# A change to a kernel

A Trainium2 kernel in raw Bass. Each change is traced through the code before it is run; then its result is given, and at the end why.

## The inputs

From the reference program:

~~~python
D_MODEL = 1024
BATCH = 1
SEQ = 512
DEPTH = 2
HEAD_DIM_ATTN = 64
N_HEADS_SB = 8
N_HEADS_DIL = 8
WIDTH_SB = N_HEADS_SB * HEAD_DIM_ATTN
WIDTH_DIL = N_HEADS_DIL * HEAD_DIM_ATTN
ATTN_WIDTH = WIDTH_SB + WIDTH_DIL
DIL_CONFIGS = ((128, 1), (512, 4), (2048, 16))
Q_BLOCK = 128
NUM_BUCKETS = 32
MAX_DISTANCE = 2048
N_HEADS_MLSTM = 8
HEAD_DIM_MLSTM = D_MODEL // N_HEADS_MLSTM
MLSTM_WIDTH = N_HEADS_MLSTM * HEAD_DIM_MLSTM
MLSTM_CHUNK = 128
CONV_WIDTH = 4
FORGET_BIAS_LO = 3.0
FORGET_BIAS_HI = 6.0
D_FF = 2816
N_EVEN = (DEPTH + 1) // 2
N_ODD = DEPTH // 2
EPS = 1e-6
RMS_EPS = 1e-6
LN_EPS = 1e-5
MIX_WIDTH = D_MODEL
POOL_WIDTH = MIX_WIDTH // 2
POOL_WINDOWS = (2, 4, 8, 16)
POOL_GROUPS = len(POOL_WINDOWS)
POOL_GROUP_DIM = POOL_WIDTH // POOL_GROUPS
SSM_WIDTH = MIX_WIDTH - POOL_WIDTH
SSM_GROUP_DIM = 16
SSM_GROUPS = SSM_WIDTH // SSM_GROUP_DIM
SSM_STATE = 64
DT_MIN = 0.001
DT_MAX = 0.1
CONV_CHANNELS = D_MODEL
CONV_KERNEL = 31
N_EVEN_2 = (DEPTH + 1) // 2
def setup_inputs(seed=0):
    out = dict(first_inputs(seed))
    for name, value in second_inputs(seed + 1).items():
        if name != "x":
            out[name + "_2"] = value
    return out
def setup_inputs(seed=0):
    import zlib
    import numpy as np
    out = dict(_drawn_inputs(seed))
    spreads = {}
    factors = {'mlstm_head_g': 21.919,
     'even_norm_2': 3.741,
     'pool_scale_2': 7.115,
     'ssm_log_dt_2': 41.688,
     'ssm_a_re_2': 64.0,
     'ssm_a_im_2': 37.752,
     'ssm_b_re_2': 55.376,
     'ssm_b_im_2': 50.432,
     'ssm_c_re_2': 54.648,
     'ssm_c_im_2': 51.72,
     'odd_norm_2': 4.361,
     'conv_b_2': 22.722,
     'conv_ln_g_2': 18.569,
     'conv_ln_b_2': 51.012}
    for name, (base, spread) in spreads.items():
        noise = np.random.default_rng([zlib.crc32(name.encode()), seed]).standard_normal(out[name].shape)
        drawn = base * np.exp(spread * noise) if base else spread * noise
        out[name] = jnp.asarray(drawn.astype(out[name].dtype))
    for name, factor in factors.items():
        out[name] = (out[name] * factor).astype(out[name].dtype)
    return out
~~~

## The kernel

This version passes the check below. Parts that the changes do not touch are left out, as marked.

~~~python
from contextlib import ExitStack
import numpy as np
import concourse.bass as bass
from concourse import mybir
F32 = mybir.dt.float32
F32R = mybir.dt.float32r
ALU = mybir.AluOpType
ACT = mybir.ActivationFunctionType
AX = mybir.AxisListType
P = 128
T = 512
D = 1024
KD = D // P
FF = 2816
KF = FF // P
DN = (8, 8, 6)
NB_BUCKETS = 32
RING = 4
SLOT = KD * P
HEADS = 8
EPS_RMS = 1e-6
EPS_LN = 1e-5
CONV_K = 31
PAD = CONV_K - 1
MCONV_K = 4
NSTATE_T = 16
TWO_PI = 6.2831845
ROUND = 12582912.0
NEG = -1e30
STRIP_W = 5 * P
OFF = (0, 512, 896, 1152)
PACKED = 1280
SECTIONS = []
for _name, _kinds in (("ffn0", "f"), ("attn", "a"), ("ffn1", "f"), ("ffn2", "f"), ("mlstm", "m"),
                      ("ffn3", "f"), ("even", "e"), ("odd", "o")):
    SECTIONS += {
        "f": [(_name + ".gu", 2 * KF), (_name + ".dn", len(DN) * KD)],
        "a": [("attn.qk", 16), ("attn.v", 8), ("attn.out", 8)],
        "m": [("mlstm.qk", 16), ("mlstm.v", 8), ("mlstm.o", 8), ("mlstm.out", 8)],
        "e": [("even.in", 16), ("even.glu", 4), ("even.out", 8)],
        "o": [("odd.in", 24), ("odd.out", 8)],
    }[_kinds]
BLK, TILE = {}, {}
_b = _t = 0
for _name, _n in SECTIONS:
    BLK[_name], TILE[_name] = _b, _t
    _b += _n
    _t += KD if _name.endswith(("dn", "glu")) else _n
NBLK = dict(SECTIONS)
BLOCKS = _b
SPLIT = {}
# ... lines 52 to 56 left out
TNO = {}
# ... lines 58 to 61 left out
NORMS = ["ffn0.pre", "ffn0.post", "attn.pre", "attn.post", "ffn1.pre", "ffn1.post", "ffn2.pre", "ffn2.post",
         "mlstm.pre", "mlstm.post", "ffn3.pre", "ffn3.post", "even.pre", "odd.pre", "odd.ln", "final"]
ACC = {n: i for i, n in enumerate(n for n in NORMS if n != "odd.ln")}
ACC_STEPS = KD + 1
PRE = [n for n in NORMS if not n.endswith(("post", "ln"))]
UPD = ["ffn0", "attn", "ffn1", "ffn2", "mlstm", "ffn3", "even", "odd"]
VEC = {}
# ... lines 69 to 72 left out
    VEC[_name] = _c
    _c += _n
NVEC = _c
GCOL = {"ffn0.pre": 0, "ffn0.post": 8, "attn.pre": 16, "attn.post": 24, "ffn1.pre": 32, "ffn1.post": 40,
        "ffn2.pre": 48, "ffn2.post": 56, "mlstm.pre": 64, "mlstm.post": 72, "ffn3.pre": 80, "ffn3.post": 88,
        "even.pre": VEC["even_norm"], "odd.pre": VEC["odd_norm"], "final": VEC["final_norm"]}
C_ID, C_TRI, C_ONE, C_INV = 0, P, 2 * P, 3 * P
NCONST = C_INV + 64
def skewed(scratch):
    w = HEADS * STRIP_W
    return bass.AP(tensor=scratch.tensor, offset=scratch.offset + P - 1,
                   ap=[[w - 1, P], [STRIP_W, HEADS], [1, T]])
def build(nc, x_in, weights, vecs, consts, rel_bias, buckets, w_gates, pool_w, bst, cst, scratch, out):
    ctx = ExitStack()
    with ctx:
        def sem(name):
            return ctx.enter_context(nc.semaphore(name))
        def chunks(ap, n=None):
            return ap.rearrange("p (a n) -> p a n", n=n or T)
        def at(buf, i):
            return buf[:, bass.ds(i, 1), :].rearrange("p a n -> p (a n)")
        base = (nc.sbuf_base + 31) // 32 * 32
        X, XH, XL, HF, MIX = 0, 4096, 8192, 12288, 16384
        RAW = MIX + 24576
        WH, WL = RAW + RING * SLOT, RAW + RING * SLOT + 2 * SLOT
        REST = WL + 2 * SLOT
        def place(name, col, cols, dtype=F32):
            return nc.alloc_sbuf_tensor_at(name + "_sb", [P, cols], dtype, offset=base + 4 * col)
# ... lines 101 to 116 left out
        def sb(name, cols):
            rest[0] += cols
            return place(name, rest[0] - cols, cols)
        cst_sb = sb("consts", NCONST)
        vec = sb("vecs", (NVEC + 7) // 8 * 8)[:, 0:NVEC]
        rstd = sb("rstd", T)
# ... lines 123 to 134 left out
        def region(start, n):
            return mix[:, start:start + n]
# ... lines 137 to 145 left out
        zin = chunks(region(4096, 8 * T))
        cosT = chunks(region(8192, 16 * T))
        sinT = chunks(region(16384, 16 * T))
        gpad = region(0, KD * (T + PAD)).rearrange("p (a n) -> p a n", n=T + PAD)
        cc = chunks(region(4608, KD * T))
        zz = chunks(region(8704, KD * T))
        banks = ctx.enter_context(nc.psum_tensor("banks", [P, 8, T], F32))
        lin = [banks[:, i, :] for i in range(4)]
        ps_n = banks[:, 7, :]
        w_loaded = [sem(f"w_loaded{i}") for i in range(RING)]
        blocks_done = sem("blocks_done")
        tiles_freed = sem("tiles_freed")
        gate_act = sem("gate_act")
        in_loaded = sem("in_loaded")
        squares = sem("squares")
        sumsq_ready = sem("sumsq_ready")
        acc_ready = sem("acc_ready")
        branch_sq = sem("branch_sq")
        gate_scaled = sem("gate_scaled")
        up_scaled = sem("up_scaled")
        g_mul = sem("g_mul")
        std_ready = sem("std_ready")
        rstd_ready = sem("rstd_ready")
        xn_ready = sem("xn_ready")
        scaled = sem("scaled")
        x_ready = sem("x_ready")
        prep = sem("prep")
        prep_act = sem("prep_act")
        prep_pe = sem("prep_pe")
        prep_pool = sem("prep_pool")
        strip_line = sem("strip_line")
        strip_out = sem("strip_out")
        strip_in = sem("strip_in")
        out_done = sem("out_done")
        pool_turn = sem("pool_turn")
        tab = sem("tab")
        w_hi = sem("w_hi")
        w_split = sem("w_split")
        t_ready = sem("t_ready")
        hi_ready = sem("hi_ready")
        h_hi = sem("h_hi")
        h_lo = sem("h_lo")
        a_oh = sem("a_oh")
# ... lines 189 to 254 left out
        o_conv = sem("o_conv")
# ... lines 256 to 259 left out
        o_v = sem("o_v")
# ... lines 261 to 275 left out
        POSTS = ["ffn0", "attn", "ffn1", "ffn2", "mlstm", "ffn3"]
        FREE0 = 4
        def g_of(name, c):
            col = GCOL[name] + c
            return vec[:, col:col + 1]
        def high_part(act, name, s, k=0):
            if isinstance(k, int) and BLK[name] + k + s + 2 >= BLOCKS:
                return
            act.wait_ge(w_loaded[(s + 2) % RING], 16 * (BLK[name] // RING + (s + 2) // RING + 1) + 4 * k)
            act.wait_ge(blocks_done, BLK[name] + s + 1 + k)
            act.activation(wh[:, s % 2, :], raw[:, (s + 2) % RING, :], ACT.Copy).then_inc(w_hi, 1)
        def low_part(pool, name, s, k=0):
            if isinstance(k, int) and BLK[name] + k + s + 2 >= BLOCKS:
                return
            pool.wait_ge(w_hi, BLK[name] + s + 3 + k)
            pool.tensor_tensor(wl[:, s % 2, :], raw[:, (s + 2) % RING, :], wh_f[:, s % 2, :],
                               ALU.subtract).then_inc(w_split, 1)
        def first_parts(eng, low):
            for s in range(2):
                if low:
                    eng.wait_ge(w_hi, s + 1)
                    eng.tensor_tensor(wl[:, s, :], raw[:, s, :], wh_f[:, s, :], ALU.subtract).then_inc(w_split, 1)
                else:
                    eng.wait_ge(w_loaded[s], 16)
                    eng.activation(wh[:, s, :], raw[:, s, :], ACT.Copy).then_inc(w_hi, 1)
        def low_parts(pool, name):
            with pool.Fori(0, NBLK[name] // 4) as i:
                for s in range(4):
                    low_part(pool, name, s, 4 * i)
        def split_high(act, key, n=KD, src=None, order=None):
            for j in range(n):
                c = order[j] if order else j
                act.wait_ge(t_ready, TNO[key] + j + 1)
                act.activation(xh[:, c, :], (hf if src is None else src)[:, c, :], ACT.Copy).then_inc(hi_ready, 1)
        def split_low(pool, key, n=KD, src=None, order=None):
            for j in range(n):
                c = order[j] if order else j
                pool.wait_ge(hi_ready, SPLIT[key] + j + 1)
                pool.tensor_tensor(xl[:, c, :], (hf if src is None else src)[:, c, :], xh_f[:, c, :],
                                   ALU.subtract).then_inc(xn_ready, 1)
        DT, XR, PHI, R_, EM, SER, MASK, E1, SI, S2, CO, NR, NI, KRE, KIM, DEN, TA, TB = range(0, 288, 16)
        NMX, LSUM, RL = 288, 296, 304
        def col(c, n=16):
            return small[:, c:c + n]
# ... lines 320 to 323 left out
        LB = NB_BUCKETS + 1
        def prep_tensor(pe):
            pe.wait_ge(prep, 2)
            for hh in range(HEADS):
                if hh >= 2:
                    pe.wait_ge(prep_act, hh - 1)
                for half in range(2):
                    last = pe.matmul(banks[:, 2 * (hh % 2) + half, 0:320], rb8[0:LB, hh, :],
                                     bk[0:LB, 320 * half:320 * half + 320], start=True, stop=True)
                last.then_inc(prep_pe, 1)
        def prep_scalar(act):
# ... lines 335 to 339 left out
            act.wait_ge(in_loaded, 48)
            act.activation(std[:, 0:1], vec[:, 0:1], ACT.Copy).then_inc(a_w, 1)
            act.activation(std[:, 1:2], vec[:, 0:1], ACT.Copy).then_inc(a_oev, 1)
            act.activation(std[:, 2:3], vec[:, 0:1], ACT.Copy).then_inc(a_oev2, 1)
            act.activation(std[:, 3:4], vec[:, 0:1], ACT.Copy).then_inc(a_tc, 1)
            act.activation(std[:, 4:5], vec[:, 0:1], ACT.Copy).then_inc(m_ebc, 1)
            act.activation(std[:, 5:6], vec[:, 0:1], ACT.Copy).then_inc(m_sqr, 1)
            act.activation(std[:, 6:7], vec[:, 0:1], ACT.Copy).then_inc(s_buc, 1)
            for hh in range(HEADS):
                act.wait_ge(prep_pe, hh + 1)
                act.activation(lines[:, hh, :].rearrange("p (a n) -> p a n", a=2),
                               banks[:, 2 * (hh % 2):2 * (hh % 2) + 2, 0:320], ACT.Copy).then_inc(prep_act, 1)
            act.wait_ge(prep_act, HEADS)
            act.dma_start(scratch, region(0, HEADS * STRIP_W)).then_inc(strip_out, 16)
            act.activation(col(DT), vec[:, VEC["log_dt"]:VEC["log_dt"] + 16], ACT.Exp).then_inc(prep_exp, 1)
            act.wait_ge(strip_out, 16)
            act.wait_ge(prep_x, 1)
            act.activation(col(E1), col(XR), ACT.Exp).then_inc(prep_exp, 1)
            act.activation(col(SI), col(PHI), ACT.Sin, scale=TWO_PI).then_inc(prep_exp, 1)
            act.activation(col(S2), col(PHI), ACT.Sin, scale=TWO_PI / 2).then_inc(prep_exp, 1)
        def prep_vector(dve):
            chain = [0]
            def link(ins):
                chain[0] += 1
                ins.then_inc(prep, 1)
                dve.wait_ge(prep, chain[0])
            link(dve.memset(rb[NB_BUCKETS:LB, :], 1.0))
            dve.wait_ge(strip_line, 64)
            link(dve.tensor_copy(rb8[0:LB, :, :], rb[0:LB, :].unsqueeze(2).to_broadcast([LB, HEADS, P])))
            dve.memset(eps[:, 0:1], EPS_RMS)
            dve.memset(eps[:, 1:2], EPS_LN)
            dve.memset(negones[:, :], -1.0).then_inc(tiles_freed, FREE0)
            dve.memset(rstd[:, 0:1], 0.0).then_inc(a_sadd, 2)
            dve.memset(rstd[:, 1:2], 0.0).then_inc(m_dm, 1)
            dve.memset(rstd[:, 2:3], 0.0).then_inc(m_p, 1)
            dve.memset(rstd[:, 3:4], 0.0).then_inc(m_dn, 1)
            dve.memset(rstd[:, 4:5], 0.0).then_inc(m_hid, 2)
            dve.memset(rstd[:, 5:6], 0.0).then_inc(s_rot, 2)
            dve.memset(rstd[:, 7:8], 0.0).then_inc(a_t, 2)
            dve.memset(rstd[:, 8:9], 0.0).then_inc(conv_act, 2)
            dve.memset(rstd[:, 11:12], 0.0).then_inc(h_lo, 2)
            dve.memset(rstd[:, 9:10], 0.0).then_inc(s_pr, 1)
            dve.memset(rstd[:, 10:11], 0.0).then_inc(s_ym, 1)
            dve.memset(rstd[:, 6:7], 0.0).then_inc(s_ych, 1)
            dve.wait_ge(in_loaded, 48)
            for c in (8, 40, 56, 88):
                dve.tensor_scalar(vec[:, c:c + 8], vec[:, c:c + 8], 0.5, None, ALU.mult).then_inc(halved, 1)
            dve.wait_ge(halved, 4)
            are, aim = (vec[:, VEC[n]:VEC[n] + 16] for n in ("a_re", "a_im"))
            tt = dve.tensor_tensor
            ts = dve.tensor_scalar
            dve.wait_ge(prep_exp, 1)
            link(tt(col(XR), are, col(DT), ALU.mult))
            link(tt(col(TA), aim, col(DT), ALU.mult))
            link(ts(col(TA), col(TA), float(1 / (2 * np.pi)), None, ALU.mult))
            link(ts(col(TB), col(TA), ROUND, ROUND, ALU.add, ALU.subtract))
            tt(col(PHI), col(TA), col(TB), ALU.subtract).then_inc(prep_x, 1)
            dve.wait_ge(prep_x, 1)
            link(ts(col(TA), col(XR), 0.5, -0.5, ALU.min, ALU.max))
            link(dve.memset(col(SER), 1.0))
            for k in range(9, 1, -1):
                link(dve.scalar_tensor_tensor(col(SER), col(SER), 1.0 / k, col(TA), ALU.mult, ALU.mult))
                link(ts(col(SER), col(SER), 1.0, None, ALU.add))
# ... lines 403 to 428 left out
        def evac(eng, name, n, fn):
            with eng.Fori(0, n // 4) as i:
                for m in range(4):
                    high_part(eng, name, m, 4 * i)
                    fn(i, m).then_inc(tiles_freed, 1)
# ... lines 434 to 441 left out
        def zcols(kb):
            return (banks[:, 0, :], banks[:, 1, 0:384], banks[:, 2, 0:256], banks[:, 2, 256:384])[kb]
        def packed(buf, kb):
            return buf[:, OFF[kb]:OFF[kb] + T - P * kb]
        def two(buf):
            return buf[:, 0:T], buf[:, T:PACKED].rearrange("p (a n) -> p a n", a=2)
        def attention_in_scalar(act):
            for c in range(16):
                high_part(act, "attn.qk", c % 4, c - c % 4)
                act.activation(qkT[:, c, :], lin[c % 4], ACT.Copy,
                               scale=0.125 if c // 4 % 2 == 0 else 1.0).then_inc(tiles_freed, 1)
            for half, dst in enumerate((va, vd)):
                for s in range(4):
                    high_part(act, "attn.v", s, 4 * half)
                for t in range(4):
                    act.activation(dst[:, t, :], lin[t], ACT.Copy).then_inc(tiles_freed, 1)
        def attention_in_vector(dve):
            pass
        def attention_pool(pool):
            low_parts(pool, "attn.qk")
            low_parts(pool, "attn.v")
            pool.wait_ge(tiles_freed, FREE0 + TILE["attn.v"] + 8)
            with pool.Fori(0, 4) as i:
                pool.tensor_copy(qp, at(qkT, i))
# ... lines 466 to 469 left out
                pool.tensor_copy(vdp.rearrange("p (a n) -> p a n", a=4),
                                 vd[:, :, bass.ds(P * i, P)]).then_inc(a_staged, 1)
                for e in range(2):
                    for buf, signal, done, base in ((sp_[e], a_spr, a_sp, 1), (wk[e], a_w, a_wm, 2)):
# ... lines 474 to 486 left out
                    def scores(qb):
                        pe.wait_ge(a_sadd, 4 * u + qb + 1)
                        pe.matmul(banks[:, 3 + qb % 2, 0:P * (qb + 1)], qdp[rows, P * qb:P * (qb + 1)],
                                  kdp[rows, 0:P * (qb + 1)], start=True, stop=True).then_inc(a_s, 1)
                    def turn(qb):
                        pe.wait_ge(a_p, 4 * u + qb + 1)
                        pe.wait_ge(a_tc, 4 * u + qb + 1)
                        for kb in range(qb + 1):
                            last = pe.transpose(banks[:, 5, P * kb:P * (kb + 1)],
                                                ssb[qb % 2][:, P * kb:P * (kb + 1)], ident)
                        last.then_inc(a_t, 1)
# ... lines 498 to 544 left out
                    def exps(qb):
                        act.wait_ge(a_mx, 4 * u + qb + 1)
                        n = P * (qb + 1)
                        act.activation(ssb[qb % 2][:, 0:n], ssb[qb % 2][:, 0:n], ACT.Exp,
                                       bias=small[:, NMX + qb:NMX + qb + 1],
                                       accum_out=small[:, LSUM + qb:LSUM + qb + 1]).then_inc(a_exp, 1)
                    def copy_turned(qb):
                        act.wait_ge(a_t, 4 * u + qb + 3)
                        for kb in range(qb + 1):
                            o = OFF[kb] + P * (qb - kb)
                            last = act.activation(pT[e][:, o:o + P], banks[:, 5, P * kb:P * (kb + 1)], ACT.Copy)
                        last.then_inc(a_tc, 1)
# ... lines 557 to 583 left out
                    def add_bias(qb):
                        n = P * (qb + 1)
                        dve.wait_ge(a_s, 4 * u + qb + 1)
                        dve.wait_ge(a_t, 4 * u + qb + 1)
                        dve.tensor_tensor(ssb[qb % 2][:, 0:n], banks[:, 3 + qb % 2, 0:n],
                                          strip[:, bass.ds(u, 1), T - n:T].rearrange("p a n -> p (a n)"),
                                          ALU.add).then_inc(a_sadd, 1)
                        dve.wait_ge(a_sadd, 4 * u + qb + 3)
                        dve.tensor_reduce(small[:, NMX + qb:NMX + qb + 1], ssb[qb % 2][:, 0:n], AX.X, ALU.max,
                                          negate=True).then_inc(a_mx, 1)
                    def normalise(qb):
                        n = P * (qb + 1)
                        dve.wait_ge(a_exp, 4 * u + qb + 1)
                        dve.reciprocal(small[:, RL + qb:RL + qb + 1],
                                       small[:, LSUM + qb:LSUM + qb + 1]).then_inc(a_rl, 1)
                        dve.wait_ge(a_rl, 4 * u + qb + 1)
                        dve.tensor_scalar(ssb[qb % 2][:, 0:n], ssb[qb % 2][:, 0:n],
                                          small[:, RL + qb:RL + qb + 1], None, ALU.mult).then_inc(a_p, 1)
# ... lines 602 to 633 left out
        def gates_tensor(pe):
            pe.wait_ge(strip_line, 64)
            for g in range(2):
                for k in range(KD):
                    last = pe.matmul(banks[0:HEADS, 4 + g, :], wg[:, 2 * HEADS * k + HEADS * g:
                                                                 2 * HEADS * k + HEADS * (g + 1)],
                                     hf[:, k, :], start=(k == 0), stop=(k == KD - 1))
            last.then_inc(g_pe, 1)
# ... lines 642 to 726 left out
            def link(ins):
                chain[0] += 1
                ins.then_inc(g_chain, 1)
                dve.wait_ge(g_chain, chain[0])
# ... lines 731 to 820 left out
        def tables_pool(pool):
            pool.wait_ge(e_bb, 8)
            pool.iota(iota_t, [[1, T]], base=0, channel_multiplier=0,
                      allow_small_or_imprecise_dtypes=True).then_inc(iota_ready, 1)
# ... lines 825 to 838 left out
        def tables_scalar(act, n):
            act.wait_ge(tab, n + 1)
            act.activation(at(sinT, n), at(sinT, n), ACT.Sin, scale=TWO_PI)
            act.activation(at(cosT, n), at(cosT, n), ACT.Sin, scale=TWO_PI).then_inc(tab_act, 1)
# ... lines 843 to 859 left out
        Y_ORDER = (4, 5, 6, 7, 0, 1, 2, 3)
        def even_tensor(pe):
# ... lines 862 to 866 left out
            def drive(c, j):
                n = 4 * c + j
                rows = slice(32 * j, 32 * j + 32)
                if j == 0:
                    pe.wait_ge(s_staged, c + 1)
                pe.wait_ge(s_buc, n + 1)
                for q in range(2):
                    last = pe.matmul(banks[:, 4 + q, :], bts[q][rows, :], ucs[rows, :], start=True, stop=True)
                last.then_inc(s_bu, 1)
            def read_out(c, j):
                n = 4 * c + j
                rows = slice(32 * j, 32 * j + 32)
                if j == 0:
                    pe.wait_ge(s_ych, c + 1)
                pe.wait_ge(s_pr, n + 2)
                for q, k in enumerate((0, 1, 2, 2)):
                    last = pe.matmul(banks[rows, 6, :], cs[k][:, rows], pr[q], start=(q == 0), stop=(q == 3),
                                     skip_group_check=True)
                last.then_inc(s_ym, 1)
# ... lines 886 to 891 left out
            pe.wait_ge(xn_ready, SPLIT["glu"] + 4)
            pe.wait_ge(tiles_freed, FREE0 + TILE["even.glu"])
            for b in range(4):
                pe.wait_ge(w_split, BLK["even.glu"] + b + 1)
                if b >= 2:
                    pe.wait_ge(tiles_freed, FREE0 + TILE["even.glu"] + 2 * b - 2)
                for vg in range(2):
                    for k in range(4):
# ... lines 900 to 908 left out
            pe.wait_ge(xn_ready, SPLIT["even.y"] + 8)
            pe.wait_ge(tiles_freed, FREE0 + TILE["even.out"])
        def even_scalar(act):
            for lo, dst, func in ((0, uin, ACT.Copy), (8, zin, ACT.Silu)):
# ... lines 913 to 918 left out
            for q in range(2):
                act.activation(bt[q], banks[:, 4 + q, :], ACT.Copy).then_inc(e_btc, 1)
            def take(c, j):
                n = 4 * c + j
                act.wait_ge(s_bu, n + 1)
                act.wait_ge(s_rot, n + 1)
                act.activation(br[j % 2], banks[:, 4, :], ACT.Copy)
                act.activation(bi[j % 2], banks[:, 5, :], ACT.Copy).then_inc(s_buc, 1)
            with act.Fori(0, 4) as c:
                take(c, 0)
# ... lines 929 to 932 left out
            for b in range(4):
                high_part(act, "even.glu", b)
                if b >= 2:
                    act.wait_ge(tiles_freed, FREE0 + TILE["even.glu"] + 2 * b - 2)
                act.activation(sig_e[b % 2], lin[2 * (b % 2) + 1], ACT.Sigmoid).then_inc(e_sig, 1)
            split_high(act, "even.y", order=Y_ORDER)
# ... lines 939 to 941 left out
        def residual(dve, name):
            with dve.Fori(0, 2) as i:
                for m in range(4):
                    dve.wait_ge(blocks_done, BLK[name] + 4 * i + m + 1)
                    dve.tensor_tensor(at(x, 4 * i + m), at(x, 4 * i + m), lin[m], ALU.add).then_inc(tiles_freed, 1)
        def even_vector(dve):
            ts, tt, stt = dve.tensor_scalar, dve.tensor_tensor, dve.scalar_tensor_tensor
            dve.wait_ge(e_loaded, 64)
            def v3(ap):
                return ap.rearrange("p (a n) -> p a n", a=NSTATE_T)
            def gain(c):
                return col(c).unsqueeze(2).to_broadcast([P, NSTATE_T, 32])
# ... lines 954 to 960 left out
            for q in range(2):
                ts(c_neg[q], c_raw[q], -1.0, None, ALU.mult).then_inc(e_bb, 1)
            tables_vector(dve)
            dve.wait_ge(tab_act, NSTATE_T)
# ... lines 965 to 1006 left out
            for b in range(4):
                dve.wait_ge(e_sig, b + 1)
                tt(hf[:, 4 + b, :], lin[2 * (b % 2)], sig_e[b % 2], ALU.mult).then_inc(tiles_freed, 2)
                dve.wait_ge(tiles_freed, FREE0 + TILE["even.glu"] + 2 * b + 2)
                tt(hf[:, 4 + b, :], hf[:, 4 + b, :], zin[:, 4 + b, :], ALU.mult).then_inc(t_ready, 1)
            for g in range(4):
# ... lines 1013 to 1017 left out
        def even_pool(pool):
            pool.wait_ge(xn_ready, SPLIT["even"] + 8)
            for dst, src in ((b_raw[0], bst[0]), (b_raw[1], bst[1]), (c_raw[0], cst[0]), (c_raw[1], cst[1])):
                pool.dma_start(dst, src).then_inc(e_loaded, 16)
            tables_pool(pool)
            low_parts(pool, "even.in")
            pool.wait_ge(e_btc, 2)
            tt = pool.tensor_tensor
            with pool.Fori(0, 4) as c:
                pool.tensor_copy(ucs, at(uin, c))
                for dst, src in ((bts[0], bt[0]), (bts[1], bt[1]), (cs[0], c_raw[0]), (cs[1], c_neg[0]),
                                 (cs[2], c_neg[1])):
                    last = pool.tensor_copy(dst, src[:, bass.ds(P * c, P)])
                last.then_inc(s_staged, 1)
                for j in range(4):
                    n = 4 * c + j
                    co, si = at(cosT, n), at(sinT, n)
                    pool.wait_ge(s_y, n + 1)
                    pool.wait_ge(s_ym, n + 1)
                    tt(pr[0], co, yr, ALU.mult)
                    tt(pr[1], si, yi, ALU.mult)
                    tt(pr[2], si, yr, ALU.mult)
                    tt(pr[3], co, yi, ALU.mult).then_inc(s_pr, 1)
                pool.wait_ge(s_ym, 4 * c + 5)
            split_low(pool, "glu", 4, uin)
            low_parts(pool, "even.glu")
            split_low(pool, "even.y", order=Y_ORDER)
            low_parts(pool, "even.out")
        sig_o = chunks(region(12800, KD * T))
        mean = region(16896, T)
        def odd_tensor(pe):
            for c in range(KD):
                pe.wait_ge(o_conv, c + 1)
                last = pe.matmul(banks[:, 6, :], ones, cc[:, c, :], start=(c == 0), stop=(c == KD - 1))
            last.then_inc(o_sum, 1)
            sumsq_of(pe, squares, 64)
            pe.wait_ge(xn_ready, SPLIT["odd.y"] + 8)
            pe.wait_ge(tiles_freed, FREE0 + TILE["odd.out"])
        def odd_scalar(act):
            with act.Fori(0, 4) as i:
                for s in range(2):
                    high_part(act, "odd.in", 2 * s, 4 * i)
                    high_part(act, "odd.in", 2 * s + 1, 4 * i)
                    g = gpad[:, bass.ds(2 * i + s, 1), PAD:PAD + T].rearrange("p a n -> p (a n)")
                    act.activation(g, lin[2 * s], ACT.Copy)
                    act.activation(at(sig_o, 2 * i + s), lin[2 * s + 1], ACT.Sigmoid).then_inc(tiles_freed, 2)
            with act.Fori(0, 2) as i:
                for m in range(4):
                    high_part(act, "odd.in", m, 4 * i + 16)
                    act.activation(at(zz, 4 * i + m), lin[m], ACT.Silu).then_inc(tiles_freed, 1)
            act.wait_ge(sumsq_ready, norm_no["odd.ln"])
            for c in range(KD):
                act.wait_ge(o_cen, c + 2)
                act.activation(sq[:, c, :], cc[:, c, :], ACT.Square).then_inc(squares, 1)
            take_std(act, "odd.ln")
            for c in range(KD):
                act.wait_ge(o_n, c + 1)
                b = VEC["ln_b"] + c
                act.activation(cc[:, c, :], cc[:, c, :], ACT.Silu, bias=vec[:, b:b + 1]).then_inc(o_s, 1)
            split_high(act, "odd.y")
            for s in range(NBLK["odd.out"]):
                high_part(act, "odd.out", s % 4, s - s % 4)
        def odd_vector(dve):
            ts, tt, stt = dve.tensor_scalar, dve.tensor_tensor, dve.scalar_tensor_tensor
            dve.memset(gpad[:, :, 0:PAD], 0.0).then_inc(o_v, 1)
            dve.wait_ge(o_v, 1)
            cw = VEC["conv_w"]
            with dve.Fori(0, 4) as i:
                for s in range(2):
                    dve.wait_ge(tiles_freed, FREE0 + TILE["odd.in"] + 4 * i + 2 * s + 2)
                    g = gpad[:, bass.ds(2 * i + s, 1), :].rearrange("p a n -> p (a n)")
                    c = at(cc, 2 * i + s)
                    tt(g[:, PAD:PAD + T], g[:, PAD:PAD + T], at(sig_o, 2 * i + s), ALU.mult).then_inc(g_mul, 1)
                    dve.wait_ge(g_mul, 2 * i + s + 1)
                    def w(tap):
                        return vec[:, bass.ds(2 * CONV_K * i + (cw + CONV_K * s + tap), 1)]
                    ts(c, g[:, 0:T], w(0), vec[:, bass.ds(2 * i + (VEC["conv_b"] + s), 1)], ALU.mult,
                       ALU.add).then_inc(o_v, 1)
                    for tap in range(1, CONV_K):
                        dve.wait_ge(o_v, (CONV_K - 1) * (2 * i + s) + tap + 1)
                        last = stt(c, g[:, tap:tap + T], w(tap), c, ALU.mult, ALU.add)
                        last.then_inc(o_v if tap < CONV_K - 1 else o_conv, 1)
            dve.wait_ge(o_sum, 1)
            ts(mean, banks[:, 6, :], 1.0 / D, None, ALU.mult).then_inc(o_cen, 1)
            dve.wait_ge(o_cen, 1)
            for c in range(KD):
                tt(cc[:, c, :], cc[:, c, :], mean, ALU.subtract).then_inc(o_cen, 1)
            norm_stats(dve, "odd.ln")
            for c in range(KD):
                b = VEC["ln_g"] + c
                stt(cc[:, c, :], cc[:, c, :], vec[:, b:b + 1], rstd[:, :], ALU.mult, ALU.mult).then_inc(o_n, 1)
            for c in range(KD):
                dve.wait_ge(o_s, c + 1)
                tt(hf[:, c, :], cc[:, c, :], zz[:, c, :], ALU.mult).then_inc(t_ready, 1)
            residual(dve, "odd.out")
        def take_std(act, name):
            n = norm_no[name]
            which = 1 if name == "odd.ln" else 0
            act.wait_ge(sumsq_ready, n + 1)
            act.activation(std[:, :], ps_n, ACT.Sqrt, bias=eps[:, which:which + 1],
                           scale=1.0 / D).then_inc(std_ready, 1)
        def norm_stats(dve, name):
            n = norm_no[name]
            dve.wait_ge(std_ready, n + 1)
            dve.reciprocal(rstd[:, :], std[:, :]).then_inc(rstd_ready, 1)
            dve.wait_ge(rstd_ready, n + 1)
        def acc_start(dve, name):
            dve.memset(acc[:, :], 0.0).then_inc(acc_ready, 1)
        def acc_add(dve, name, chunk, k):
            dve.wait_ge(acc_ready, ACC_STEPS * ACC[name] + 1 + k)
            dve.tensor_tensor(acc[:, :], acc[:, :], chunk, ALU.add).then_inc(acc_ready, 1)
        def sum_acc(pe, name):
            pe.wait_ge(acc_ready, ACC_STEPS * (ACC[name] + 1))
            if norm_no[name] > 0:
                pe.wait_ge(std_ready, norm_no[name])
            pe.matmul(ps_n, ones, acc[:, :], start=True, stop=True).then_inc(sumsq_ready, 1)
        def sumsq_of(pe, signal, base, buf=sq):
            for c in range(KD):
                pe.wait_ge(signal, base + c + 1)
                last = pe.matmul(ps_n, ones, buf[:, c, :], start=(c == 0), stop=(c == KD - 1))
            last.then_inc(sumsq_ready, 1)
        def product3(pe, dst, q, t, in_hi, in_lo, first, last):
            cols = slice(t * P, (t + 1) * P)
            pe.matmul(dst, wh[:, q, cols], in_hi, start=first, stop=False)
            pe.matmul(dst, wl[:, q, cols], in_hi, start=False, stop=False)
            return pe.matmul(dst, wh[:, q, cols], in_lo, start=False, stop=last)
        def block_mm(pe, dst, q, hi, lo, n=KD, k0=0, total=KD):
            for k in range(n):
                last = product3(pe, dst, q, k, hi[:, k0 + k, :], lo[:, k0 + k, :], k0 + k == 0,
                                k0 + k == total - 1)
            last.then_inc(blocks_done, 1)
# ... lines 1149 to 1153 left out
            def load(i, s):
                sp.dma_start(raw[:, s, :], weights[bass.ds(4 * i + s, 1)].rearrange("b p n -> (b p) n")
                             ).then_inc(w_loaded[s], 16)
# ... lines 1157 to 1166 left out
        def _(pe):
            def linear(name, lo=0, hi=None):
                hi = NBLK[name] if hi is None else hi
                with pe.Fori(lo // 4, hi // 4) as i:
                    for s in range(4):
                        pe.wait_ge(w_split, BLK[name] + s + 1 + 4 * i)
                        pe.wait_ge(tiles_freed, FREE0 + TILE[name] + 4 * i + s - 3)
                        block_mm(pe, lin[s], s % 2, xh, xl)
            def token_major(name):
                for half in range(2):
                    pe.wait_ge(tiles_freed, FREE0 + TILE[name] + 4 * half)
                    for b in range(4):
                        pe.wait_ge(w_split, BLK[name] + 4 * half + b + 1)
# ... lines 1180 to 1189 left out
            def ffn(name, idx):
                gu, dn_ = name + ".gu", name + ".dn"
                pe.wait_ge(tiles_freed, FREE0 + TILE[gu])
                pe.wait_ge(w_split, BLK[gu] + 2)
                for k in range(KD):
# ... lines 1195 to 1204 left out
                with pe.Fori(1, KF // 2) as i:
                    for s in range(4):
                        pe.wait_ge(w_split, BLK[gu] + s + 1 + 4 * i)
                        if s % 2 == 0:
                            pe.wait_ge(tiles_freed, FREE0 + TILE[gu] + 4 * i + s - 2)
                        block_mm(pe, lin[s], s % 2, xh, xl)
                pe.wait_ge(tiles_freed, FREE0 + TILE[dn_])
                pe.wait_ge(h_lo, 2 + KF * (idx + 1))
                with pe.Fori(0, 2) as i:
                    for m in range(4):
                        pe.wait_ge(tiles_freed, FREE0 + TILE[dn_] + 4 * i + m - 3)
                        k0 = 0
                        for j, n in enumerate(DN):
# ... lines 1218 to 1225 left out
            pe.wait_ge(xn_ready, SPLIT["attn"] + 8)
            pe.wait_ge(tiles_freed, FREE0 + TILE["attn.qk"])
            linear("attn.qk")
            token_major("attn.v")
            attention_tensor(pe)
            pe.wait_ge(tiles_freed, FREE0 + TILE["attn.out"])
            linear("attn.out")
            sum_acc(pe, "attn.post")
# ... lines 1234 to 1236 left out
            pe.wait_ge(xn_ready, SPLIT["mlstm"] + 8)
            pe.wait_ge(tiles_freed, FREE0 + TILE["mlstm.qk"])
            gates_tensor(pe)
            linear("mlstm.qk")
            token_major("mlstm.v")
            pe.wait_ge(tiles_freed, FREE0 + TILE["mlstm.o"])
            linear("mlstm.o")
            mlstm_tensor(pe)
# ... lines 1245 to 1248 left out
            pe.wait_ge(xn_ready, SPLIT["even"] + 8)
            pe.wait_ge(tiles_freed, FREE0 + TILE["even.in"])
            linear("even.in")
            even_tensor(pe)
            linear("even.out")
            sum_acc(pe, "odd.pre")
            pe.wait_ge(xn_ready, SPLIT["odd"] + 8)
            pe.wait_ge(tiles_freed, FREE0 + TILE["odd.in"])
            linear("odd.in")
            odd_tensor(pe)
# ... lines 1259 to 1261 left out
        def _(act):
            def square_x(u, ffn_name=None):
                for c in range(KD):
                    if u == 0:
                        act.wait_ge(in_loaded, 48)
                    elif u <= 6:
                        act.wait_ge(x_ready, 8 * (u - 1) + c + 1)
                    else:
                        act.wait_ge(tiles_freed, FREE0 + TILE[("even.out", "odd.out")[u - 7]] + c + 1)
                    if ffn_name:
                        act.activation(xh[:, c, :], x[:, c, :], ACT.Copy,
                                       scale=g_of(ffn_name + ".pre", c)).then_inc(hi_ready, 1)
                    act.activation(hf[:, c, :], x[:, c, :], ACT.Square).then_inc(squares, 1)
            def branch_out(name):
                per = NBLK[name] // KD
                dst = sq if per > 1 else mix_sq
                with act.Fori(0, 2) as i:
                    for m in range(4):
                        for j in range(per):
                            high_part(act, name, per * m + j, 4 * per * i)
                        act.activation(at(dst, 4 * i + m), lin[m], ACT.Square).then_inc(branch_sq, 1)
                        act.activation(at(hf, 4 * i + m), lin[m], ACT.Copy).then_inc(tiles_freed, 1)
            def ffn(name, idx):
                gu = name + ".gu"
                def silu(i, s):
                    act.wait_ge(gate_scaled, KF * idx + 2 * i + s + 1)
                    act.activation(sg[:, s, :], sg[:, s, :], ACT.Silu).then_inc(gate_act, 1)
                def hidden_high(i, s):
                    act.wait_ge(tiles_freed, FREE0 + TILE[gu] + 4 * i + 2 * s + 2)
                    act.activation(at(hh, 2 * i + s), ht[:, s, :], ACT.Copy).then_inc(h_hi, 1)
                for s in range(2):
                    high_part(act, gu, s)
# ... lines 1294 to 1341 left out
        def _(dve):
            def sum_squares(name):
                u = pre_no[name]
                acc_start(dve, name)
                for c in range(KD):
                    dve.wait_ge(squares, 8 * u + (8 if name == "final" else 0) + c + 1)
                    acc_add(dve, name, hf[:, c, :], c)
                norm_stats(dve, name)
            def branch_squares(name):
                buf = sq if name.startswith("ffn") else mix_sq
                acc_start(dve, name + ".post")
                base = 8 * POSTS.index(name)
                with dve.Fori(0, 2) as i:
                    for m in range(4):
                        dve.wait_ge(branch_sq, base + 4 * i + m + 1)
                        acc_add(dve, name + ".post", at(buf, 4 * i + m), 4 * i + m)
            def pre(name):
                sum_squares(name)
                for c in range(KD):
                    dve.scalar_tensor_tensor(hf[:, c, :], x[:, c, :], g_of(name, c), rstd[:, :],
                                             ALU.mult, ALU.mult).then_inc(t_ready, 1)
            LAG = 3
            def low_x(dve, name, c):
                dve.wait_ge(hi_ready, SPLIT[name] + c + 1)
                dve.scalar_tensor_tensor(xl[:, c, :], x[:, c, :], g_of(name + ".pre", c), xh_f[:, c, :],
                                         ALU.mult, ALU.subtract).then_inc(xn_ready, 1)
            def post(name, next_ffn=None):
                branch_squares(name)
                norm_stats(dve, name + ".post")
                n = 8 * POSTS.index(name)
                for c in range(KD + LAG):
                    if c < KD:
                        dve.scalar_tensor_tensor(hf[:, c, :], hf[:, c, :], g_of(name + ".post", c), rstd[:, :],
                                                 ALU.mult, ALU.mult).then_inc(scaled, 1)
                    if next_ffn and c >= LAG:
                        low_x(dve, next_ffn, c - LAG)
            def ffn(name, idx, next_ffn=None):
                sum_squares(name + ".pre")
                gu, dn = name + ".gu", name + ".dn"
                with dve.Fori(0, KF // 2) as i:
                    for s in range(2):
                        n = 2 * i + (KF * idx + s)
                        dve.wait_ge(blocks_done, BLK[gu] + 4 * i + 2 * s + 1)
                        dve.wait_ge(tiles_freed, FREE0 + TILE[gu] + 4 * i + 2 * s - 2)
                        dve.tensor_tensor(sg[:, s, :], lin[2 * s], rstd[:, :], ALU.mult).then_inc(gate_scaled, 1)
                        dve.wait_ge(blocks_done, BLK[gu] + 4 * i + 2 * s + 2)
                        dve.wait_ge(h_lo, n + 1)
                        dve.tensor_tensor(ht[:, s, :], lin[2 * s + 1], rstd[:, :], ALU.mult).then_inc(up_scaled, 1)
                        dve.wait_ge(gate_act, n + 1)
                        dve.wait_ge(up_scaled, n + 1)
# ... lines 1392 to 1413 left out
        def _(pool):
            def update(name):
                n = 8 * POSTS.index(name)
                for c in range(KD):
                    pool.wait_ge(scaled, n + c + 1)
                    pool.tensor_tensor(x[:, c, :], x[:, c, :], hf[:, c, :], ALU.add).then_inc(x_ready, 1)
            def ffn(name, idx):
                gu = name + ".gu"
                def hidden_low(i, s):
                    pool.wait_ge(h_hi, KF * idx + 2 * i + s + 1)
                    pool.sem_inc(pool_turn, 1)
                    pool.tensor_tensor(at(hl, 2 * i + s), ht[:, s, :], at(hh_f, 2 * i + s),
                                       ALU.subtract).then_inc(h_lo, 1)
# ... lines 1427 to 1435 left out
                        hidden_low(i, s)
                low_parts(pool, name + ".dn")
                update(name)
            first_parts(pool, True)
            ffn("ffn0", 0)
            pool.wait_ge(blocks_done, BLK["attn.qk"])
            pool.dma_start(strip, skewed(scratch)).then_inc(strip_in, 16)
            split_low(pool, "attn")
            attention_pool(pool)
            low_parts(pool, "attn.out")
            update("attn")
            ffn("ffn1", 1)
            ffn("ffn2", 2)
            split_low(pool, "mlstm")
            mlstm_pool(pool)
            low_parts(pool, "mlstm.out")
            update("mlstm")
            ffn("ffn3", 3)
            split_low(pool, "even")
            even_pool(pool)
            split_low(pool, "odd")
            low_parts(pool, "odd.in")
            split_low(pool, "odd.y")
            for s in range(NBLK["odd.out"]):
                low_part(pool, "odd.out", s % 4, s - s % 4)
def bucket(d):
    if d < 16:
        return d
    return min(16 + int(np.log(d / 16) / np.log(2048 / 16) * 16), NB_BUCKETS - 1)
def bias_columns():
    table = np.zeros((NB_BUCKETS + 1, STRIP_W), np.float32)
    for c in range(STRIP_W):
        d = T - 1 - c
        count = 0 if d < 0 else (d <= 128) + (d % 4 == 0) + (d % 16 == 0)
        if d >= 0:
            table[bucket(d), c] = 1.0
        table[NB_BUCKETS, c] = np.log(count) if count else NEG
    return table
def constants():
    c = np.zeros((P, NCONST), np.float32)
    c[:, C_ID:C_ID + P] = np.eye(P)
    c[:, C_TRI:C_TRI + P] = -np.tril(np.ones((P, P)))
    c[:, C_ONE:C_ONE + P] = 1.0
    for g, w in enumerate((2, 4, 8, 16)):
        c[:, C_INV + 16 * g:C_INV + 16 * (g + 1)] = 1.0 / np.minimum(np.arange(1, 17), w)
    return c
def kernel(**inputs):
# ... lines 1483 to 1485 left out
    def blocks(w):
        k, n = w.shape
        return w.reshape(k // P, P, n // P, P).transpose(2, 1, 0, 3).reshape(n // P, P, k)
    def row_blocks(w):
        return w.reshape(4, 2, P, T).transpose(0, 2, 1, 3).reshape(4, P, 2 * T)
    def pairs(u, v):
        return np.stack([u, v], 1).reshape(-1, *u.shape[1:])
    def ffn(layer, j):
        w8.append(pairs(blocks(a["ffn_w_gate"][layer, j]), blocks(a["ffn_w_up"][layer, j])))
        down = np.zeros((KD, P, len(DN) * SLOT), np.float32)
        down[:, :, 0:FF] = blocks(a["ffn_w_down"][layer, j])
        w8.append(down.reshape(KD, P, len(DN), SLOT).transpose(0, 2, 1, 3).reshape(-1, P, SLOT))
# ... lines 1498 to 1527 left out
    def per_channel(v):
        return v.reshape(-1, P).T
    def per_state(v):
        return np.broadcast_to(v.reshape(32, -1), (32, 64)).reshape(NSTATE_T, P).T
# ... lines 1532 to 1544 left out
    def diagonal(v):
        out = np.zeros((NSTATE_T, 2, 64, 2, 16), np.float32)
        v = v.reshape(NSTATE_T, 2, 64, 16)
        out[:, 0, :, 0] = v[:, 0]
        out[:, 1, :, 1] = v[:, 1]
        return out.reshape(NSTATE_T, P, 32).transpose(1, 0, 2).reshape(P, 512)
# ... lines 1551 to 1560 left out
    args = [nc.dram_tensor(k, v.shape, F32, kind="ExternalInput").ap() for k, v in arrays.items()]
    scratch = nc.dram_tensor("scratch", (P, HEADS * STRIP_W), F32, kind="Internal").ap()
    out = nc.dram_tensor("out", (P, KD, T), F32, kind="ExternalOutput").ap()
# ... lines 1564 to 1567 left out
~~~

## The check

Each version is built for the chip and then run in the instruction-level simulator with its race detector on. The run must end, and the outputs must be finite and agree with the reference within bounds. A version can fail by a data race, a semaphore race, a deadlock, NaN or inf, wrong values, a read of memory that it has not written, or a refusal by the build. The simulator fills memory that was never written with NaN and refuses most reads of bytes that still belong to an earlier tile.

## Change 1, to the kernel above

~~~diff
--- before.py
+++ after.py
@@ -22,6 +22,7 @@
 EPS_LN = 1e-5
 CONV_K = 31
 PAD = CONV_K - 1
+POOL_TAPS = 7
 MCONV_K = 4
 NSTATE_T = 16
 TWO_PI = 6.2831845
@@ -164,6 +165,8 @@
         gate_scaled = sem("gate_scaled")
         up_scaled = sem("up_scaled")
         g_mul = sem("g_mul")
+        tap_prod = sem("tap_prod")
+        tap_sum = sem("tap_sum")
         std_ready = sem("std_ready")
         rstd_ready = sem("rstd_ready")
         xn_ready = sem("xn_ready")
@@ -378,6 +381,7 @@
             dve.memset(rstd[:, 7:8], 0.0).then_inc(a_t, 2)
             dve.memset(rstd[:, 8:9], 0.0).then_inc(conv_act, 2)
             dve.memset(rstd[:, 11:12], 0.0).then_inc(h_lo, 2)
+            dve.memset(rstd[:, 12:13], 0.0).then_inc(tap_sum, 1)
             dve.memset(rstd[:, 9:10], 0.0).then_inc(s_pr, 1)
             dve.memset(rstd[:, 10:11], 0.0).then_inc(s_ym, 1)
             dve.memset(rstd[:, 6:7], 0.0).then_inc(s_ych, 1)
@@ -1045,6 +1049,8 @@
             low_parts(pool, "even.out")
         sig_o = chunks(region(12800, KD * T))
         mean = region(16896, T)
+        tap_acc = sig_o
+        taps = [region(17408 + T * j, T) for j in range(POOL_TAPS)]
         def odd_tensor(pe):
             for c in range(KD):
                 pe.wait_ge(o_conv, c + 1)
@@ -1061,6 +1067,13 @@
                     g = gpad[:, bass.ds(2 * i + s, 1), PAD:PAD + T].rearrange("p a n -> p (a n)")
                     act.activation(g, lin[2 * s], ACT.Copy)
                     act.activation(at(sig_o, 2 * i + s), lin[2 * s + 1], ACT.Sigmoid).then_inc(tiles_freed, 2)
+                    act.wait_ge(g_mul, 2 * i + s + 1)
+                    act.wait_ge(tap_sum, POOL_TAPS * (2 * i + s) + 1)
+                    for j in range(POOL_TAPS):
+                        tap = CONV_K - POOL_TAPS + j
+                        g = gpad[:, bass.ds(2 * i + s, 1), tap:tap + T].rearrange("p a n -> p (a n)")
+                        w = vec[:, bass.ds(2 * CONV_K * i + (VEC["conv_w"] + CONV_K * s + tap), 1)]
+                        act.activation(taps[j], g, ACT.Copy, scale=w).then_inc(tap_prod, 1)
             with act.Fori(0, 2) as i:
                 for m in range(4):
                     high_part(act, "odd.in", m, 4 * i + 16)
@@ -1083,20 +1096,23 @@
             dve.wait_ge(o_v, 1)
             cw = VEC["conv_w"]
             with dve.Fori(0, 4) as i:
+                own = CONV_K - POOL_TAPS
+                gs = [gpad[:, bass.ds(2 * i + s, 1), :].rearrange("p a n -> p (a n)") for s in range(2)]
+                cs_ = [at(cc, 2 * i + s) for s in range(2)]
+                for tap in range(own):
+                    for s in range(2):
+                        w = vec[:, bass.ds(2 * CONV_K * i + (cw + CONV_K * s + tap), 1)]
+                        if tap == 0:
+                            dve.wait_ge(g_mul, 2 * i + s + 1)
+                            ts(cs_[s], gs[s][:, 0:T], w, vec[:, bass.ds(2 * i + (VEC["conv_b"] + s), 1)],
+                               ALU.mult, ALU.add).then_inc(o_v, 1)
+                        else:
+                            dve.wait_ge(o_v, 2 * own * i + 2 * (tap - 1) + s + 2)
+                            stt(cs_[s], gs[s][:, tap:tap + T], w, cs_[s], ALU.mult, ALU.add).then_inc(o_v, 1)
                 for s in range(2):
-                    dve.wait_ge(tiles_freed, FREE0 + TILE["odd.in"] + 4 * i + 2 * s + 2)
-                    g = gpad[:, bass.ds(2 * i + s, 1), :].rearrange("p a n -> p (a n)")
-                    c = at(cc, 2 * i + s)
-                    tt(g[:, PAD:PAD + T], g[:, PAD:PAD + T], at(sig_o, 2 * i + s), ALU.mult).then_inc(g_mul, 1)
-                    dve.wait_ge(g_mul, 2 * i + s + 1)
-                    def w(tap):
-                        return vec[:, bass.ds(2 * CONV_K * i + (cw + CONV_K * s + tap), 1)]
-                    ts(c, g[:, 0:T], w(0), vec[:, bass.ds(2 * i + (VEC["conv_b"] + s), 1)], ALU.mult,
-                       ALU.add).then_inc(o_v, 1)
-                    for tap in range(1, CONV_K):
-                        dve.wait_ge(o_v, (CONV_K - 1) * (2 * i + s) + tap + 1)
-                        last = stt(c, g[:, tap:tap + T], w(tap), c, ALU.mult, ALU.add)
-                        last.then_inc(o_v if tap < CONV_K - 1 else o_conv, 1)
+                    dve.wait_ge(o_v, 2 * own * i + 2 * (own - 1) + s + 2)
+                    dve.wait_ge(tap_sum, POOL_TAPS * (2 * i + s + 1) + 1)
+                    tt(cs_[s], cs_[s], at(tap_acc, 2 * i + s), ALU.add).then_inc(o_conv, 1)
             dve.wait_ge(o_sum, 1)
             ts(mean, banks[:, 6, :], 1.0 / D, None, ALU.mult).then_inc(o_cen, 1)
             dve.wait_ge(o_cen, 1)
@@ -1454,7 +1470,27 @@
             split_low(pool, "even")
             even_pool(pool)
             split_low(pool, "odd")
-            low_parts(pool, "odd.in")
+            def gated(i, s):
+                pool.wait_ge(tiles_freed, FREE0 + TILE["odd.in"] + 4 * i + 2 * s + 2)
+                pool.sem_inc(pool_turn, 1)
+                g = gpad[:, bass.ds(2 * i + s, 1), PAD:PAD + T].rearrange("p a n -> p (a n)")
+                pool.tensor_tensor(g, g, at(sig_o, 2 * i + s), ALU.mult).then_inc(g_mul, 1)
+            with pool.Fori(0, 4) as i:
+                for s in range(2):
+                    low_part(pool, "odd.in", 2 * s, 4 * i)
+                    low_part(pool, "odd.in", 2 * s + 1, 4 * i)
+                    gated(i, s)
+                    a = at(tap_acc, 2 * i + s)
+                    for j in range(1, POOL_TAPS):
+                        pool.wait_ge(tap_prod, POOL_TAPS * (2 * i + s) + j + 1)
+                        if j > 1:
+                            pool.wait_ge(tap_sum, POOL_TAPS * (2 * i + s) + j)
+                        pool.sem_inc(pool_turn, 1)
+                        pool.tensor_tensor(a, taps[0] if j == 1 else a, taps[j],
+                                           ALU.add).then_inc(tap_sum, 2 if j == POOL_TAPS - 1 else 1)
+            with pool.Fori(4, 6) as i:
+                for s in range(4):
+                    low_part(pool, "odd.in", s, 4 * i)
             split_low(pool, "odd.y")
             for s in range(NBLK["odd.out"]):
                 low_part(pool, "odd.out", s % 4, s - s % 4)
~~~

### Trace

1. The diff, in order.
 - `POOL_TAPS = 7`; two semaphores, `tap_prod` and `tap_sum`.
 - `prep_vector`: a memset of `rstd[:, 12:13]` increments `tap_sum` by 1.
 - `tap_acc = sig_o`; `taps` are seven 512-column regions of `mix` from 17408.
 - `odd_scalar`: per chunk, ScalarE waits on `g_mul` and `tap_sum`, then writes seven scaled shifts of `gpad` to `taps`, each incrementing `tap_prod`.
 - `odd_vector`: the gate multiply leaves VectorE, which keeps taps 0 to 23, interleaves two chunks and adds `tap_acc`.
 - GpSimd: `low_parts(pool, "odd.in")` becomes a loop with the gate multiply and six adds per chunk, then a loop over blocks 16 to 23.

2. Space. The last tap ends at 17408 + 7·512 = 20992 columns, inside `mix` (24576 columns before `RAW`). `mean` is 16896 to 17407, `sig_o` 12800 to 16895, `zz` 8704 to 12799, `cc` 4608 to 8703 and `gpad` 0 to 4335. None meets `taps`. The even section's `sinT` covers 16384 to 24575, but its readers in `even_pool` are earlier on GpSimd, which ends that section on a wait for `s_ym`, and ScalarE writes a tap only after a later GpSimd `g_mul`. No overlap remains open there.

3. Counts of `tap_sum`. Prep gives 1. One chunk gives five increments of 1 and one of 2, so 7. With n = 2i + s, before chunk n it stands at 7n + 1, exactly ScalarE's wait. GpSimd at j = 2 waits 7n + 2, reached by j = 1; at j = 6 it waits 7n + 6, reached by j = 5. VectorE waits 7(n+1) + 1: 8 for chunk 0, 29 for chunk 3, 57 for chunk 7. All are reachable, and reuse of `taps` waits for the last add of the previous chunk.

4. Counts of `tap_prod`. Chunk 0 raises it to 7, and GpSimd's first add waits 2, so both `taps[0]` and `taps[1]` are written. At n = 7 the last wait is 49 + 7 = 56, the full total.

5. Counts of `o_v`. The memset gives 1. Each trip then gives 24·2 = 48. For i = 0, tap 1, s = 0 the wait is 2: memset plus the first `ts`. For s = 1 it is 3. At tap 23, s = 1 the wait is 44 + 1 + 2 = 47, the value after tap 22 of chunk 1. Before the final add for s = 1 it is 46 + 1 + 2 = 49. At i = 3 everything shifts by 144. Each dependent accumulation has its own wait.

6. Could the engines block one another? ScalarE issues `high_part` for 2s and 2s+1, evacuates, increments `tiles_freed` by 2, then waits for `g_mul`. GpSimd does the matching two `low_part`s, waits `tiles_freed` at 4i + 2s + 2 past the base, multiplies and raises `g_mul`. ScalarE then supplies the products that the adds need. TensorE has two blocks split ahead. No cycle shows. The tail `Fori(4, 6)` gives k = 16 and 20, matching `high_part(act, "odd.in", m, 4 * i + 16)`.

7. Operand rules. GpSimd touches only SBUF in the new code. The ScalarE scale is a `[P, 1]` SBUF operand, which the Trainium skill's ScalarE page lists as legal for ACTIVATE. The `vec` columns were loaded before prep passed `in_loaded`.

8. `tap_acc` aliases `sig_o`. Does the first add destroy a gate still needed? `gated` reads `sig_o` chunk n and raises `g_mul`; the products wait on that, and the first add waits on the products. The gate has been consumed by then.

9. Who writes the bytes that ScalarE's products read? The read is `gpad[:, bass.ds(2 * i + s, 1), tap:tap + T]` with tap from 24 to 30. At j = 0 it covers columns 24 to 535. Columns 30 to 541 come from ScalarE's copy and GpSimd's multiply, covered by `act.wait_ge(g_mul, 2 * i + s + 1)`. Columns 24 to 29 are left padding, since `PAD` is 30. Their only odd-section writer is `dve.memset(gpad[:, :, 0:PAD], 0.0).then_inc(o_v, 1)` on VectorE.

10. Does anything order that memset before the ScalarE read? The old code had one reader, VectorE, behind `dve.wait_ge(o_v, 1)`. The new ScalarE code waits on `g_mul` and `tap_sum` only. `g_mul` now comes from GpSimd, which waits for `tiles_freed`, `w_hi` and `xn_ready`, never `o_v`. For chunk 0 `tap_sum` is satisfied at 1 by prep, far earlier than the memset.

11. Is there an indirect path? `tiles_freed` in this section is incremented by ScalarE; `blocks_done` by TensorE, whose chain runs through `w_split`, `xn_ready` and `sumsq_ready`. VectorE's contribution to that chain is `acc_ready` and the `t_ready` increments of the odd pre-norm. These have to be issued before `odd_vector`: its gate depends on odd.in, which depends on that norm. The call order itself is left out, but the reverse order would stall. The memset follows them, and its own increment is `o_v`. VectorE's next increments are also `o_v`, after `g_mul`. Moreover `o_v` is waited on by VectorE alone in the printed code. So no release from VectorE after the memset reaches ScalarE or GpSimd before the chunk 0 products.

12. In time, the memset probably finishes well before the first matmuls of odd.in, so values may be right. The engines are nonetheless unsynchronized without a semaphore, as the Trainium skill's architecture overview says: order rests on semaphores, and concurrent access without them is a hazard. The write and read of columns 24 to 29 are unordered. The first exposed product is tap 24 of chunk 0; chunks 0 and 1 are both read before any forced link to VectorE exists.

13. Remaining place: VectorE's reads of `gs` wait on `g_mul`, and its padding reads follow `dve.wait_ge(o_v, 1)`. Its read of `tap_acc` follows the matching `tap_sum`. These are closed.

14. Forecast: counts, space and progress close, while the gate's move to GpSimd removes the VectorE release that carried the padding memset. ScalarE's read of that padding has no order with VectorE's write, on any schedule. The race detector should report a data race on `gpad`; no earlier fault is visible.

Verdict before the run: it fails with a data race (chance of passing: 9 in 100).

### Result

The version failed with a data race.

~~~text
RaceCondition: Single-core race (core 0)
READ(mix_sb_54) without proper synchronization with prior op WRITE(mix_sb_54) which is DVE instruction #1182, but this READ is only synchronized with DVE instructions through #1181.
Prior Instruction I-9058 : DVE Memset out=[dt.float32@mix_sb_54_set:[[24576, 128], [542, 8], [1, 30]]] mode=Const constant=0  update:S[o_v]++1
Current Instruction I-6732 : ACT Activation out=[dt.float32@mix_sb_54_set+17408:[[24576, 128], [1, 512]]] in=[dt.float32@mix_sb_54_set:R[Activation_tmp_6722][[24576, 128], [1, 512]], 0, dt.float32@vecs_sb_61_set:R[Activation_tmp_6730][[528, 128], [1, 1]], 0] func=ActivationFunctionType.Copy  update:S[tap_prod]++1
~~~

## Why change 1 failed

Another version passed the same check. Against the failing version:

~~~diff
--- before.py
+++ after.py
@@ -1060,6 +1060,7 @@
             pe.wait_ge(xn_ready, SPLIT["odd.y"] + 8)
             pe.wait_ge(tiles_freed, FREE0 + TILE["odd.out"])
         def odd_scalar(act):
+            act.wait_ge(o_v, 1)
             with act.Fori(0, 4) as i:
                 for s in range(2):
                     high_part(act, "odd.in", 2 * s, 4 * i)
~~~

The message names the pair: the VectorE memset I-9058 and the ScalarE product I-6732. The memset, `dve.memset(gpad[:, :, 0:PAD], 0.0).then_inc(o_v, 1)`, writes columns 0 to 29 of each chunk. The change makes ScalarE read `gpad` at `tap:tap + T`. The output offset 17408 is `taps[0]`, so the tap is 31 − 7 = 24 and the read covers columns 24 to 535, of which 24 to 29 are padding.

The new ScalarE code waits only on `g_mul` and `tap_sum`. The change moved `g_mul` to GpSimd, and the first `tap_sum` wait is met by the prep memset. Neither carries `o_v`, so ScalarE is ordered after VectorE only through #1181, while the memset is #1182. In the passing kernel VectorE itself read the padding, behind `dve.wait_ge(o_v, 1)`.

The repair `act.wait_ge(o_v, 1)` at the top of `odd_scalar` is met only by the memset's completion, as the later `o_v` increments follow it. It makes a real order, so it cures the race.

The rule comes from the message and from the Trainium skill's architecture overview: engines synchronize only through semaphores. On a chip the hazard is real, but the memset likely lands before the first odd.in product; whether a run would be harmed is unclear (not run).

The trace in hindsight. Steps 9 to 11 decided it. Step 2: `even_pool` "ends that section on a wait for `s_ym`" is false: `pool.wait_ge(s_ym, 4 * c + 5)` ends its loop trip, and `split_low` and `low_parts` follow. Step 10: GpSimd waits for "`tiles_freed`, `w_hi` and `xn_ready`" is wrong for this section: `split_low` waits `hi_ready` and increments `xn_ready`. Step 11: that ScalarE increments `tiles_freed` in this section holds for odd.in only; `residual` increments it on VectorE for even.out, before the memset, and for odd.out, after the products, so the step's conclusion stands. Step 12: "chunks 0 and 1 are both read before any forced link" understates: the loop's waits (`w_loaded`, `blocks_done`, `g_mul`, `tap_sum`) bring no VectorE release after the memset, so all eight chunks are exposed. The counts in steps 3 to 5 recompute correctly. Step 11 inferred call order from left-out lines; #1181 against #1182 settles that the link stops before the memset. The passing run settles the doubts on counts and progress in the simulator only.

To carry over. When work moves to another engine, check every byte of its shifted reads, padding included, for a wait on whichever engine wrote them; an order that the old engine had by its own wait does not travel with the work.
